# A change to a kernel

A Trainium2 kernel in raw Bass. Each change is traced through the code before it is run; then its result is given, and at the end why.

## The inputs

From the reference program:

~~~python
D_MODEL = 2048
BATCH = 1
SEQ = 256
DEPTH = 1
CHUNK = 64
MLSTM_HEADS = 8
MLSTM_WIDTH = D_MODEL
MLSTM_HEAD_DIM = MLSTM_WIDTH // MLSTM_HEADS
QK_CONV_WIDTH = 4
POOL_GROUPS = 4
POOL_WIDTH = D_MODEL // 2
POOL_GROUP_DIM = POOL_WIDTH // POOL_GROUPS
POOL_WINDOWS = (2, 4, 8, 16)
RMS_EPS = 1e-6
IN_SPLITS = (MLSTM_WIDTH, MLSTM_WIDTH, MLSTM_WIDTH, MLSTM_WIDTH, MLSTM_WIDTH,
             MLSTM_HEADS, MLSTM_HEADS, POOL_WIDTH, POOL_WIDTH, D_MODEL, D_MODEL)
IN_WIDTH = 5 * MLSTM_WIDTH + 2 * MLSTM_HEADS + 2 * POOL_WIDTH + 2 * D_MODEL
N_META = 16
D_MIX = D_MODEL
Q_BLOCK = 128
ROPE_THETA = 10000.0
A_HEADS = 8
A_QK_DIM = 64
A_V_DIM = 2 * A_QK_DIM
A_WIDTH = A_HEADS * A_V_DIM
B_HEADS = 8
B_Q_LORA = 512
B_KV_LORA = 256
B_NOPE = 128
B_ROPE = 64
B_V_DIM = 128
B_WIDTH = B_HEADS * B_V_DIM
A_Q_COLS = A_HEADS * 2 * A_QK_DIM
A_K_COLS = A_HEADS * 2 * A_QK_DIM
A_V_COLS = A_WIDTH
A_G_COLS = A_WIDTH
B_CQ_COLS = B_Q_LORA
B_CKV_COLS = B_KV_LORA
def setup_inputs(seed=0):
    out = dict(first_inputs(seed))
    for name, value in second_inputs(seed + 1).items():
        if name != "x":
            out[name + "_2"] = value
    return out
def setup_inputs(seed=0):
    import zlib
    import numpy as np
    out = dict(_drawn_inputs(seed))
    spreads = {}
    factors = {'mlstm_i_bias': 64.0,
     'qk_conv_b': 8.0,
     'mlstm_norm_w': 2.725,
     'attn_norm_w_2': 6.274,
     'diff_lambda_2': 2.871,
     'diff_subln_w_2': 32.357,
     'mla_q_norm_w_2': 8.0,
     'mla_kv_norm_w_2': 8.0,
     'final_norm_w_2': 8.195}
    for name, (base, spread) in spreads.items():
        noise = np.random.default_rng([zlib.crc32(name.encode()), seed]).standard_normal(out[name].shape)
        drawn = base * np.exp(spread * noise) if base else spread * noise
        out[name] = jnp.asarray(drawn.astype(out[name].dtype))
    for name, factor in factors.items():
        out[name] = (out[name] * factor).astype(out[name].dtype)
    return out
~~~

## The kernel

This version passes the check below. Parts that the changes do not touch are left out, as marked.

~~~python
import math
import numpy as np
import concourse.bass as bass
from concourse import mybir
F32 = mybir.dt.float32
F32R = mybir.dt.float32r
ACT = mybir.ActivationFunctionType
ALU = mybir.AluOpType
AX = mybir.AxisListType
P = 128
D = 2048
S = 256
META = 16
L2 = S + META
KC = D // P
TOK = S // P
H = 8
HD = D // H
VW = HD + 1
EPS = 1e-6
LAM0 = 0.8 - 0.6 * math.exp(-0.3 * 0)
# ... lines 22 to 48 left out
    at, out = 0, {}
# ... lines 50 to 63 left out
    out, last = [], []
# ... lines 65 to 69 left out
        last = of
# ... lines 71 to 80 left out
    at, out = 0, {}
# ... lines 82 to 85 left out
SMALL, SMALL_W = packed((
# ... lines 87 to 90 left out
CONST, CONST_W = packed((
    ("ones", 128), ("dmask", S), ("inv", 64), ("rel", KEYS),
    ("slope", 8), ("cos", L2), ("sin", L2), ("rot", 128)))
def build_program(nc, ctx, x, meta, w_stream, w_gates, pool_w, small_in, const_in, post_w, final_w, out):
# ... lines 95 to 97 left out
    R_X, R_C, R_Y, R_Z, R_V, R_T = 51200, 86016, 118784, 151872, 168576, 185024
    KB4 = 4096
    def sb(name, shape, dt, offset):
        return nc.alloc_sbuf_tensor_at(name, shape, dt, offset=BASE + offset)
# ... lines 102 to 111 left out
    def four(t, i):
        first, pitch = (0, S + RAMP[1]) if isinstance(i, int) and i == 0 else (i * 4 * S + RAMP[4], S)
        return t[:, bass.ds(first, 4 * pitch)].rearrange("p (c n) -> p c n", n=pitch)[:, :, 0:S]
# ... lines 115 to 123 left out
    vn = sb("vn", [P, TOK, H * VW], F32, R_V)
# ... lines 125 to 128 left out
    hn = sb("hn", [P, TOK, HD], F32, R_Z + 6656)
# ... lines 130 to 136 left out
    upad = sb("upad", [P, 4, META + S], F32, R_C)
# ... lines 138 to 140 left out
    poolw = sb("poolw", [P, 8, HD], F32, R_C + 17152)
# ... lines 142 to 145 left out
    const = sb("const", [P, CONST_W], F32, T3)
# ... lines 147 to 151 left out
    stat = sb("stat", [P, 144], F32, T4)
# ... lines 153 to 158 left out
    ak = sb("ak", [P, H, L2], F32, R_C + 8192)
    kn = sb("kn", [P, H, L2], F32, R_C + 16896)
# ... lines 161 to 166 stand in the diff
    qn = sb("qn", [P, H, S], F32, R_Y + 24576)
    ckvf = sb("ckvf", [P, 3, L2], F32, R_Z)
# ... lines 169 to 176 left out
    W1, W2_, W3 = R_T + 4352, R_T + 2 * 4352, R_T + 3 * 4352
    sbd = sb("sbd", [P, 2, KEYS], F32, W1)
# ... lines 179 to 185 stand in the diff
    ol = sb("ol", [P, KC, S], F32R, R_Z)
    yn = sb("yn", [P, TOK, D], F32, R_C)
    finalw = sb("finalw", [P, D], F32, R_C + 16384)
    x1r = sb("x1r", [P, TOK, D], F32, R_Y)
    ps = nc.alloc_psum_tensor("ps", [P, 8, 512], F32)
    def sm(name, a=0, n=None):
        lo, hi = SMALL[name]
        return small[:, lo + a:lo + a + (n or hi - lo - a)]
    def cn(name, a=0, n=None, p=P):
        lo, hi = CONST[name]
        return const[0:p, lo + a:lo + a + (n or hi - lo - a)]
    ident = sm("ident")
    r1row = const[:, CONST["dmask"][0]:CONST["dmask"][0] + L2]
# ... lines 199 to 202 left out
    on = sb("on", [P, TOK, D], F32, R_Z)
# ... lines 204 to 206 left out
    def sem(name):
        if name not in sems:
            sems[name] = ctx.enter_context(nc.semaphore(name))
        return sems[name]
# ... lines 211 to 220 left out
        at, outp = 0, {}
# ... lines 222 to 226 left out
    def pe_group(pe, n, frees, out_at, moving, tiles, tokens, ring=0, kcs=KC, cols=COLS, before=None,
                 chunk=lambda kc: kc, first_tile_early=False, like=None):
        hi, lo = moving
# ... lines 230 to 232 left out
        for k, turn_of in steps:
# ... lines 234 to 245 left out
            for c in range(SLOT_KC):
# ... lines 247 to 249 left out
                if tiles:
                    for m in turn_of:
# ... lines 252 to 255 left out
                        last = pe.matmul(o, lo(kc)[:, t], whr[:, c, 0:cols], start=False, stop=z)
                else:
                    two = tokens.stop - tokens.start <= S
                    for j in range(cols // P):
                        f = slice(j * P, (j + 1) * P)
# ... lines 261 to 264 left out
                        pe.matmul(out_at(j), whr[:, c, f], lo(kc)[:, tokens], start=False, stop=False,
# ... lines 266 to 272 left out
    def turned_chunk(c):
        bank = (4, 6, 2, 4)[c // 4] + c % 4 // 2
        return ps[:, bank, (c % 2) * S:(c % 2) * S + S]
# ... lines 276 to 280 left out
        return ps[:, 2 * parity:2 * parity + 2, :].rearrange("p b (j s) -> p (b j) s", j=2)
    s_x, s_small, s_const, s_wg = [sem("x_in0"), sem("x_in1")], sem("small_in"), sem("const_in"), sem("wg_in")
# ... lines 283 to 290 stand in the diff
    s_head_denominator, s_head_squares, s_head_mean, s_head_rstd, s_head_normed, s_head_turned, s_head_kept = (sem("head_denominator"), sem("head_squares"), sem("head_mean"),
                                                     sem("head_rstd"), sem("head_normed"), sem("head_turned"),
# ... lines 293 to 304 left out
    s_xkept, s_x1_squares, s_x1_mean, s_x1_rstd, s_x2_turned, s_x2_high, s_x2_low = (
# ... lines 306 to 309 left out
        sem("ckv_squares"), sem("ckv_sums"), sem("ckv_mean"), sem("ckv_rstd"), sem("ckv_diagonal"),
        sem("ckv_spread"), sem("kr_rotated"), sem("ckv_low"), sem("kpe_done"))
# ... lines 312 to 319 stand in the diff
        "sums_d", "squares", "mean", "rstd", "scale", "normed_d", "back_d", "out_d", "turned_m", "kept_m",
        "sums_m", "inverse_m", "normed_m", "back_m", "out_m")}
# ... lines 322 to 328 stand in the diff
        sp.dma_start(xn[:, 0, :], x[0:P, :]).then_inc(s_x[0], 16)
        sp.dma_start(small[:, :], small_in).then_inc(s_small, 16)
# ... lines 331 to 334 left out
        sp.dma_start(const[:, :], const_in).then_inc(s_const, 16)
        with sp.Fori(1, SLOTS // RING) as i:
            for r in range(RING):
                sp.wait_ge(split_done, i * RING + (r - RING + 1))
                sp.dma_start(raw[r][:, :, :], w_stream[bass.ds(i * RING + r, 1), :, :, :].rearrange(
# ... lines 340 to 348 left out
        sp.wait_ge(s_xkept, 16)
        sp.wait_ge(s_out, 4 * 16)
    @block.tensor
    def _(pe):
# ... lines 353 to 363 left out
        def groups(name, i, moving, token_kinds=(), before=None):
# ... lines 365 to 369 left out
            for j, kind in enumerate(kinds):
                by_token = kind in token_kinds
                pe_group(pe, FIRST[name] + i * per + off,
                         [(psum_free[j % 2], FIRST_G[name] // 2 + i * (len(kinds) // 2) + j // 2, 0)],
                         whole_bank(2 * (j % 2)) if by_token else half_bank(j % 2), moving[kind],
                         [slice(m * P, (m + 1) * P) for m in range(TOK)] if by_token else None, slice(0, S),
# ... lines 376 to 396 left out
        pe.wait_ge(s_gate_bound, 1)
# ... lines 398 to 400 left out
        last.then_inc(s_gate_turned, 1)
        def scores_of(h):
            pe.wait_ge(s_head_keys, h + 1)
            wait(pe, s_head_weights, h)
            for st in range(TOK):
                w = S - st * P
                for dt in range(2):
                    last = pe.matmul(ps[:, 5, st * S:st * S + w], kst[:, dt, st * P:(st + 1) * P],
                                     qk[:, bass.ds(h * 2 + dt, 1), st * P:S].rearrange("p o s -> p (o s)"),
                                     start=dt == 0, stop=dt == 1)
            last.then_inc(s_head_scores, 1)
        def sums_of(h):
            pe.wait_ge(s_head_weights, h + 1)
            wait(pe, s_head_normed, h)
            for t, st in ((0, 0), (1, 0), (1, 1)):
                lhs = pt[:, t * P:(t + 1) * P] if st == 0 else pt[:, S:S + P]
                last = pe.matmul(ps[:, 6 + t, 0:VW], lhs, vn[:, st, bass.ds(h * VW, VW)],
# ... lines 418 to 426 left out
        def head(i, j, k):
            g = i * 2 + j
            if k == 0:
                if not isinstance(g, int) or g >= 2:
                    turn_of(g - 2)
# ... lines 432 to 438 stand in the diff
        with pe.Fori(2, 4) as i:
            groups("OZ", i, {"o": X, "z": X}, before=lambda j, kind, k: head(i, j, k))
# ... lines 441 to 485 left out
        xtok = [slice(META, META + P), slice(META + P, L2)]
        pe.wait_ge(psum_free[0], uses[0])
        pe.wait_ge(s_meta_kept, 1)
        by_feature(xr, s_x1, s_x2_turned, [(0, 0), (0, 1), (1, 0)], 4)
        def x2_there(k):
            if k == 1:
                pe.wait_ge(psum_free[1], uses[1])
                pe.wait_ge(s_x2_low, 2)
                by_feature(xr, s_x1, s_x2_turned, [(1, 1), (0, 2), (1, 2)], 4)
            if k == 2:
                by_feature(xr, s_x1, s_x2_turned, [(0, 3), (1, 3)], 4)
# ... lines 497 to 508 left out
        pe_group(pe, n + GROUP, [(psum_free[1], uses[1], 0)], whole_bank(2, L2), X2, None, slice(0, L2), cols=384)
# ... lines 510 to 540 left out
        for stage in ("AK", "AV"):
            for j in range(2):
                pe_group(pe, FIRST[stage] + j * GROUP, both(), whole_bank(0, L2), X2, None, slice(0, L2),
                         before=lambda k: second(stage, j, k))
                used(0, 1)
        for j in range(2):
            pe_group(pe, FIRST["AQ"] + j * GROUP, [(psum_free[j], uses[j], 0)], half_bank(j), X2, None,
                     slice(META, L2), before=lambda k: second("AQ", j, k))
            used(j)
        n = FIRST["UQ"]
        for j in range(3):
            pe_group(pe, n, [(psum_free[j % 2], uses[j % 2], 0)], half_bank(j % 2), (plain(cqh), plain(cql)), None, slice(0, S),
# ... lines 553 to 556 left out
        for j in range(2):
            pe_group(pe, n, both(), whole_bank(0, L2), (plain(ckh), plain(ckl)), None, slice(0, L2), kcs=2, ring=n % RING)
            used(0, 1)
            n += 1
            if j == 0:
                pe.wait_ge(s_qpr, 1)
# ... lines 563 to 566 left out
                last.then_inc(s_qpm, 1)
        for j in range(2):
            pe_group(pe, n, both(), whole_bank(0), (plain(ckh), plain(ckl)), [slice(t * P, (t + 1) * P) for t in range(3)], None,
# ... lines 570 to 572 left out
        def scores(p, odd):
            pe.wait_ge(pair["queries"], p * 4 + 4)
            for c in range(2):
                for t, (lo, w) in enumerate(((0, K0), (K0, L2))):
# ... lines 577 to 587 stand in the diff
            for at, lo in ((0, 0), (P, K0), (2 * P, K0 + P)):
                turn(ps[:, 5, at:at + P], w[:, lo:lo + P])
            for at, lo in ((0, P), (P, K0 + 2 * P)):
                last = turn(ps[0:META, 6, at:at + P], w[:, lo:lo + META])
            last.then_inc(s, 1)
# ... lines 593 to 602 stand in the diff
            last.then_inc(s, 1)
        def quarter(p, k, odd):
            first = p if isinstance(p, int) else 2
            here = not isinstance(p, int) or p < H
            if k == 0:
                if first >= 1:
                    pe.wait_ge(pair["kept_m"], p)
                    weighted(6, vbn, p - 1, pair["sums_m"])
                if here:
                    if first < 1:
                        pe.wait_ge(s_qp, 1)
                    else:
                        pe.wait_ge(pair["max_m"], p)
                    scores(p, odd)
# ... lines 617 to 626 left out
            if k == 3 and here:
# ... lines 628 to 630 left out
                weighted(7, avn, p, pair["sums_d"])
                pe.wait_ge(pair["exp_m"], p + 1)
                turned(pm[odd], pair["turned_m"])
        def gate_group(q):
            pe_group(pe, FIRST["G"] + q * GROUP, [(s_gsum, q, 0)] if not isinstance(q, int) or q else [],
                     half_bank(0), X2, None, slice(META, L2), ring=FIRST["G"] % RING, like=FIRST["G"] + GROUP,
# ... lines 637 to 643 left out
        for j in range(4):
# ... lines 645 to 649 left out
            pe_group(pe, FIRST["W2"] + j * GROUP, [(s_y_summed, 2 * (j - 1), 0)] if j >= 2 else [(s_gsum, 4, 0) if j else (pair["max_m"], H, 0)],
                     whole_bank(2 * (1 - j % 2)), (plain(oh), plain(ol)), [slice(0, P), slice(P, S)], None,
# ... lines 652 to 654 left out
        for at, (name, kinds, times) in enumerate(STAGES):
# ... lines 656 to 694 left out
    def _(act):
        def drain():
            act.drain()
        def split(n, r, layout):
            act.wait_ge(raw_in[r], 16 * slot_turn(n, r) + 16)
            wait(act, slots_done, n - RING + 1)
            act.activation(slot_view(wh_at[r], layout), raw[r][:, :, :], ACT.Copy).then_inc(wh_done, 1)
# ... lines 702 to 706 left out
        def high_parts(hi, b, name, s):
            for p in range(2 * b, 2 * b + 2):
                for c in (2 * p, 2 * p + 1):
                    last = act.activation(hi(c), turned_chunk(c), ACT.Copy,
# ... lines 711 to 726 left out
        def evac(kind, k, i, j, done):
            if kind == "qk":
                q = i * 2 + j
                if k == 0:
                    act.wait_ge(slots_done, done)
                    wait(act, s_qk, q)
                    for jj in range(4):
                        last = act.activation(
                            work[0][:, jj, :], banks(j)[:, jj, :], ACT.Identity,
                            bias=small[:, bass.ds(SMALL["conv_b"][0] + q * 4 + jj, 1)],
                            scale=small[:, bass.ds(SMALL["conv_w"][0] + q * 16 + 4 * jj + 3, 1)])
# ... lines 738 to 741 left out
            if kind == "v" and k == 0:
                act.wait_ge(slots_done, done)
                q = i * 2 + j
                for m in range(TOK):
                    last = act.activation(
                        vn[:, m, 2 * q * VW:2 * (q + 1) * VW].rearrange("p (h d) -> p h d", h=2)[:, :, 0:HD],
                        ps[:, 2 * j + m, :].rearrange("p (h d) -> p h d", h=2), ACT.Copy)
# ... lines 749 to 756 left out
                act.wait_ge(slots_done, done)
                act.activation(work[1][:, :, :], banks(1), ACT.Sigmoid).then_inc(s_z_sigmoid, 1)
# ... lines 759 to 765 stand in the diff
                act.wait_ge(slots_done, done)
                act.wait_ge(s_y, 5)
# ... lines 768 to 790 left out
            if kind == "cq" and k == 0:
                act.wait_ge(slots_done, done)
                act.wait_ge(s_x1_rstd, 1)
                for m in range(TOK):
                    act.activation(cqn[:, m, :], ps[:, m, :], ACT.Copy, scale=stat[:, 28 + m:29 + m])
# ... lines 796 to 800 left out
            if kind == "uk" and k == 0:
                act.wait_ge(slots_done, done)
                for b in range(2):
                    act.activation(kn[:, 4 * j + 2 * b:4 * j + 2 * b + 2, :], ps[:, 2 * b:2 * b + 2, 0:L2], ACT.Copy)
                    act.drain().then_inc(psum_free[b], 1)
            if kind == "uq" and k == 0:
                act.wait_ge(slots_done, done)
                act.activation(qn[:, 4 * j:4 * j + 4, :], banks(j), ACT.Copy).then_inc(psum_free[j], 1)
            if kind == "ur" and k == 0:
                act.wait_ge(slots_done, done)
                act.activation(work[1][:, :, :], banks(0), ACT.Copy)
                act.drain().then_inc(psum_free[0], 1)
                act.sem_inc(s_qpr, 1)
# ... lines 814 to 819 stand in the diff
                act.drain().then_inc(psum_free[1], 1)
            if kind == "g" and k == (1 if isinstance(i, int) and i == 3 else 3):
                act.wait_ge(s_gsum, i + 1)
                wait(act, s_gate, i)
                act.activation(work[0][:, :, :], gates[:, bass.ds(i * 4, 4), :], ACT.Sigmoid).then_inc(s_gs, 1)
# ... lines 825 to 831 left out
        def quarter(p, k, odd, late):
            first = p if isinstance(p, int) else 2
            here = not isinstance(p, int) or p < H
            b, b1 = 64 + 40 * odd, 64 + 40 * (1 - odd)
# ... lines 836 to 842 stand in the diff
                    act.wait_ge(pair["scale"], p)
                    for m in range(TOK):
                        act.activation(ond[:, m, :], ps[:, 7, m * P:(m + 1) * P], ACT.Copy,
# ... lines 846 to 849 left out
                    for m in range(TOK):
                        act.activation(onm[:, m, :], ps[:, 6, m * P:(m + 1) * P], ACT.Copy,
                                       scale=stat[:, b1 + 32 + m:b1 + 33 + m])
                    act.drain().then_inc(pair["normed_m"], 1)
                if here and late:
                    act.wait_ge(pair["max_d"], p + 1)
                    exps([(sbd[:, c, lo:lo + w], stat[:, b + 4 + 2 * t + c:b + 5 + 2 * t + c],
                           stat[:, b + 8 + 2 * t + c:b + 9 + 2 * t + c], 0.125)
                          for t, (lo, w) in enumerate(((0, K0), (K0, L2))) for c in range(2)], p, pair["exp_d"])
            if k == 2 and here and late:
                act.wait_ge(pair["max_m"], p + 1)
                exps([(pm[odd][:, lo:lo + w], stat[:, b + 28 + t:b + 29 + t], stat[:, b + 30 + t:b + 31 + t],
                       MLA_SCALE) for t, (lo, w) in enumerate(((0, K0), (K0, L2)))], p, pair["exp_m"])
# ... lines 863 to 876 left out
        def attend(kind, k, i, j):
# ... lines 878 to 887 left out
            if kind == "ak" and j == 0 and k == 3:
                act.wait_ge(s_l1, 1)
                act.activation(stat[:, 40:42], stat[:, 40:42], ACT.Exp).then_inc(s_l2, 1)
# ... lines 891 to 894 left out
            if kind == "qk" and isinstance(i, int) and j == 0 and k == 4:
                act.wait_ge(s_wg, 16)
                act.activation(wgh[:, :, :], wg[:, :, :], ACT.Copy).then_inc(s_wgh, 1)
            if kind == "v" and i == 1 and j == 0 and k == 2:
# ... lines 899 to 904 left out
                act.activation(rows[:, 1, :], rows[:, 1, :], ACT.Ln, bias=1.0).then_inc(s_gate_log, 1)
            if kind == "v" and i == 1 and j == 0 and k == 5:
                act.wait_ge(s_gate_scanned, 1)
                act.activation(rows[:, 2, :], rows[:, 2, :], ACT.Exp, scale=-1.0).then_inc(s_gate_bound, 1)
# ... lines 909 to 924 left out
        def head_kept(h, j, ys):
            act.wait_ge(s_head_turned, h + 1)
            act.wait_ge(s_y, ys)
            act.activation(work[3][:, 2 * j:2 * j + 2, :],
                           ps[:, 4, :].rearrange("p (a s) -> p a s", a=2), ACT.Copy).then_inc(s_head_kept, 1)
        def head_squares(h):
            act.wait_ge(s_head_denominator, h + 1)
            for m in range(TOK):
                act.activation(hn[:, m, :], ps[:, 6 + m, 0:HD], ACT.Square,
                               scale=stat[:, 2 + m:3 + m], accum_out=stat[:, 4 + m:5 + m])
            act.drain().then_inc(s_head_squares, 1)
        def x1_squares(c):
            m, q = c // 2, slice(c % 2 * 1024, c % 2 * 1024 + 1024)
# ... lines 938 to 941 left out
        def x2_high_parts(b):
            act.wait_ge(s_x2_turned, b + 1)
# ... lines 944 to 958 left out
        def attend_late(kind, k, i, j):
# ... lines 960 to 963 left out
            if kind == "g" and isinstance(i, int) and i == 3 or kind == "w2" and i == 0 and j == 0:
                for turn, b in enumerate(OUT_ORDER):
                    if (kind, k) == HIGH_AT[turn]:
                        act.wait_ge(s_out_gated, turn + 1)
                        act.activation(oh[:, 4 * b:4 * b + 4, :], gates[:, 4 * b:4 * b + 4, :], ACT.Copy).then_inc(
# ... lines 969 to 973 left out
    def _(dve):
        tt, ts, stt = dve.tensor_tensor, dve.tensor_scalar, dve.scalar_tensor_tensor
        def drain():
            dve.drain()
# ... lines 978 to 982 left out
        for m in range(TOK):
            dve.wait_ge(s_x_squares, m + 1)
            ts(stat[:, m:m + 1], stat[:, m:m + 1], 1.0 / D, EPS, ALU.mult, ALU.add).then_inc(s_x_mean, 1)
            dve.wait_ge(s_rstd, m + 1)
            for q in (slice(0, D // 2), slice(D // 2, D)):
                ts(xn[:, m, q], xn[:, m, q], stat[:, 2 + m:3 + m], None, ALU.mult).then_inc(s_x_normed, 1)
        split(0, 0, LAYOUTS[0])
        def low_parts(lo, hi, b, name, s_high, s):
            for p in range(2 * b, 2 * b + 2):
                dve.wait_ge(s_high, p + 1)
                for c in (2 * p, 2 * p + 1):
                    last = stt(out=lo(c), in0=turned_chunk(c), scalar=sm(name, c, 1),
# ... lines 995 to 1000 left out
        def split_high_low(hi, lo, src, s):
            dve.tensor_copy(hi, src)
            drain()
            tt(lo, src, hi.bitcast(F32), ALU.subtract).then_inc(s, 1)
        def y_sum(q, m):
            c = slice(q * COLS, (q + 1) * COLS)
            tt(yn[:, m, c], ps[:, 2 * (1 - q % 2) + m, :], x1r[:, m, c], ALU.add).then_inc(s_y_summed, 1)
        def evac(kind, k, i, j, done):
            if kind == "qk":
# ... lines 1010 to 1023 left out
                if k == 4:
                    dve.wait_ge(s_conv_sigmoid, q + 1)
                    tt(qk[:, bass.ds(q * 4, 4), :], work[0][:, :, :], work[1][:, :, :], ALU.mult).then_inc(s_qk, 1)
# ... lines 1027 to 1083 left out
            if kind == "pb":
# ... lines 1085 to 1089 left out
                if k == 1:
                    tt(work[2][:, :, :], work[2][:, :, :], work[3][:, :, :], ALU.add)
                    drain()
                if k == 2:
                    split_high_low(mh[:, bass.ds(i * 4, 4), :], ml[:, bass.ds(i * 4, 4), :], work[2][:, :, :], s_merged)
                    drain()
            if kind == "wo" and k == 1:
# ... lines 1097 to 1099 left out
                c = slice(q * COLS, (q + 1) * COLS)
                tt(on[:, :, c], ps[:, 2 * j:2 * j + 2, :],
                   postw[:, c].unsqueeze(1).to_broadcast([P, TOK, COLS]), ALU.mult).then_inc(psum_free[j], 1)
            if kind == "cq":
                if k == 3:
                    dve.wait_ge(s_cqs, 1)
                    ts(stat[:, 36:38], stat[:, 36:38], 1.0 / COLS, EPS, ALU.mult, ALU.add).then_inc(s_cqm, 1)
                if k == 5:
                    dve.wait_ge(s_cqr, 1)
                    for m in range(TOK):
                        ts(cqn[:, m, :], cqn[:, m, :], stat[:, 38 + m:39 + m], None, ALU.mult)
# ... lines 1111 to 1126 left out
            if kind == "g" and k == 0:
                dve.wait_ge(slots_done, done)
                tt(gates[:, bass.ds(i * 4, 4), :], banks(0), r1_over(4, META), ALU.mult).then_inc(s_gsum, 1)
            if kind == "g" and k == (2 if isinstance(i, int) and i == 3 else 4):
                dve.wait_ge(s_gs, i + 1)
                g = gates[:, bass.ds(i * 4, 4), :]
# ... lines 1133 to 1139 left out
        def quarter(p, k, odd, late):
            first = p if isinstance(p, int) else 2
            here = not isinstance(p, int) or p < H
            b, b1 = 64 + 40 * odd, 64 + 40 * (1 - odd)
            segs = ((0, K0), (K0, L2))
            if k == 0 and not late:
# ... lines 1146 to 1149 left out
                if here:
                    dve.wait_ge(pair["scores_d"], p + 1)
                    for c in range(2):
                        stt(out=sbd[:, c, :], in0=cn("rel"), scalar=const[:, bass.ds(CONST["slope"][0] + p, 1)],
                            in1=ps[:, 2 + c, 0:KEYS], op0=ALU.mult, op1=ALU.add)
                    drain()
                    for t, (lo, w) in enumerate(segs):
                        dve.tensor_reduce(stat[:, b + 2 * t:b + 2 * t + 2], sbd[:, :, lo:lo + w], AX.X, ALU.max)
                    drain()
                    ts(stat[:, b + 4:b + 8], stat[:, b:b + 4], -0.125, None, ALU.mult).then_inc(pair["max_d"], 1)
            if k == 1 and not late:
                if here:
# ... lines 1162 to 1168 left out
                    for t, (lo, w) in enumerate(segs):
                        stt(out=wmix[:, lo:lo + w], in0=sbd[:, 1, lo:lo + w], scalar=stat[:, b + 16 + t:b + 17 + t],
                            in1=sbd[:, 0, lo:lo + w], op0=ALU.mult, op1=ALU.add)
                    dve.drain().then_inc(pair["mix"], 1)
                if first >= 1:
                    dve.wait_ge(pair["back_m"], p)
                    dve.tensor_copy(oall[:, bass.ds(p + H - 1, 1), :].rearrange("p o s -> p (o s)"),
                                    ps[:, 6, 0:S]).then_inc(pair["out_m"], 1)
                    dve.wait_ge(pair["back_d"], p)
                    ts(oall[:, bass.ds(p - 1, 1), :].rearrange("p o s -> p (o s)"), ps[:, 7, 0:S], sm("subln"), 0.8,
                       ALU.mult, ALU.mult).then_inc(pair["out_d"], 1)
            if k == 1 and late:
                if here:
                    dve.wait_ge(pair["scores_m"], p + 1)
                    stt(out=pm[odd][:, :], in0=cn("rel"), scalar=1e29, in1=ps[:, 4, 0:KEYS], op0=ALU.add,
                        op1=ALU.min)
                    drain()
                    for t, (lo, w) in enumerate(segs):
                        dve.tensor_reduce(stat[:, b + 26 + t:b + 27 + t], pm[odd][:, lo:lo + w], AX.X, ALU.max)
                    drain()
                    ts(stat[:, b + 28:b + 30], stat[:, b + 26:b + 28], -MLA_SCALE, None, ALU.mult).then_inc(
                        pair["max_m"], 1)
            if k == 3 and here and not late:
# ... lines 1192 to 1194 left out
                ts(stat[:, b + 20:b + 22], stat[:, b + 18:b + 20], 1.0 / P, EPS, ALU.mult, ALU.add).then_inc(
                    pair["mean"], 1)
        def attend(kind, k, i, j):
            if kind == "cq" and k in (1, 2):
                x2_low_parts(k + 1)
            if kind == "cq" and k == 4:
                dve.wait_ge(s_x1_squares, 4)
                for m in range(TOK):
                    ts(stat[:, 26 + m:27 + m], stat[:, 44 + 2 * m:45 + 2 * m], stat[:, 45 + 2 * m:46 + 2 * m], EPS,
                       ALU.add, ALU.add)
                dve.drain().then_inc(s_x1_mean, 1)
            if kind == "cq" and k == 6:
                dve.wait_ge(s_x1_rstd, 1)
                for m in range(TOK):
                    ts(diagk[:, m * P:(m + 1) * P], ident, stat[:, 28 + m:29 + m], None, ALU.mult)
# ... lines 1210 to 1215 left out
            if kind == "wo" and j == 0:
                if i == 0 and k == 6:
                    dve.wait_ge(s_meta_squares, 1)
                    ts(stat[0:META, 24:25], stat[0:META, 24:25], 1.0 / D, EPS, ALU.mult, ALU.add).then_inc(s_meta_mean, 1)
                if i == 1 and k == 0:
                    dve.wait_ge(s_meta_rstd, 1)
                    ts(metan[:, :], metan[:, :], stat[0:META, 25:26], None, ALU.mult).then_inc(s_meta_normed, 1)
# ... lines 1223 to 1230 left out
            if kind == "ak" and j == 0 and k == 1:
# ... lines 1232 to 1235 left out
                dve.tensor_reduce(stat[:, 40:42], lt, AX.X, ALU.add).then_inc(s_l1, 1)
            if kind == "ak" and j == 0 and k == 7:
# ... lines 1238 to 1244 stand in the diff
            if kind == "ak" and j == 0 and k == 5:
                dve.wait_ge(s_ckr, 1)
                for m, (t, w) in enumerate(((0, P), (P, P), (2 * P, META))):
                    ts(diagk[:, t:t + w], ident[:, P - w:P], stat[:, 33 + m:34 + m], None, ALU.mult)
                dve.drain().then_inc(s_ckd, 1)
            if kind == "ak" and j == 1 and k == 1:
# ... lines 1251 to 1256 left out
                for c in range(2):
                    dve.tensor_copy(ckh[:, c, 0:L2], f[c])
                    for t in (ckh, ckl):
                        ts(t[:, c, L2:KVP], ident[:, 0:KVP - L2], 0.0, None, ALU.mult)
# ... lines 1261 to 1264 left out
            if kind == "av" and j == 0 and k == 5:
# ... lines 1266 to 1268 left out
                tt(kpe[:, :], ckvf[:, 2, :], cn("cos"), ALU.mult)
                drain()
                tt(kpe[:, :], kpe[:, :], f, ALU.add).then_inc(s_kpe, 1)
# ... lines 1272 to 1278 left out
            if kind == "aq" and k == 5:
                dve.wait_ge(s_avm, j + 1)
# ... lines 1281 to 1286 stand in the diff
            if kind == "uk" and j == 1 and k == 0:
                dve.wait_ge(s_qpm, 1)
# ... lines 1289 to 1291 left out
                tt(qp[:, :, :], work[1][:, :, :], cn("cos", META, S).unsqueeze(1).to_broadcast(wide), ALU.mult)
                drain()
                tt(qp[:, :, :], qp[:, :, :], work[2][:, :, :], ALU.add).then_inc(s_qp, 1)
# ... lines 1295 to 1298 left out
            if kind == "g" and isinstance(i, int) and i == 3 or kind == "w2" and i == 0 and j == 0:
                for turn, b in enumerate(OUT_ORDER):
                    if (kind, k) == LOW_AT[turn]:
                        c = slice(4 * b, 4 * b + 4)
# ... lines 1303 to 1312 left out
            if kind == "v" and i == 1 and j == 0 and k == 3:
                dve.wait_ge(s_gate_log, 1)
                ts(rows[:, 2, :], rows[:, 5, :], sm("fbias")[0:H, :], 0.0, ALU.add, ALU.min)
# ... lines 1316 to 1320 left out
                dve.tensor_tensor_scan(rows[:, 3, :], rows[:, 5, :], rows[:, 2, :], 0.0, ALU.add, ALU.add)
# ... lines 1322 to 1324 left out
                dve.tensor_tensor_scan(rows[:, 1, :], rows[:, 5, :], rows[:, 4, :], 0.0, ALU.add, ALU.max)
                drain()
                tt(rows[:, 2, :], rows[:, 3, :], rows[:, 1, :], ALU.add)
                ts(rows[:, 0, :], rows[:, 1, :], -1.0, None, ALU.mult)
# ... lines 1329 to 1335 stand in the diff
                if k == 1:
                    dve.wait_ge(s_head_scores, h + 1)
                    dve.wait_ge(s_bound_in, h * 16 + 16)
                    for st in range(TOK):
                        w = S - st * P
                        stt(out=darg[:, st * S:st * S + w], in0=mrow[:, st * P:S],
                            scalar=stat[:, bass.ds(h + 32 + 8 * st, 1)], in1=cn("dmask", 0, w),
                            op0=ALU.add, op1=ALU.min)
                    dve.drain().then_inc(s_head_exponent, 1)
                if k == 2:
                    dve.wait_ge(s_head_decay, h + 1)
                    wait(dve, s_head_sums, h)
                    stt(out=pt[:, :], in0=ps[:, 5, 0:384], scalar=HD ** -0.5, in1=dmat[:, :],
# ... lines 1349 to 1357 left out
        def head_divided(h, k):
            if k == 4:
                dve.wait_ge(s_head_sums, h + 1)
                for m in range(TOK):
                    stt(out=stat[:, m:m + 1], in0=ps[:, 6 + m, HD:VW], scalar=-1.0,
                        in1=stat[:, bass.ds(h + 48 + 8 * m, 1)], op0=ALU.mult, op1=ALU.max)
                drain()
                tt(stat[:, 0:2].unsqueeze(2), stat[:, 0:2].unsqueeze(2), ps[:, 6:8, HD:VW], ALU.max)
                drain()
                dve.reciprocal(stat[:, 2:4], stat[:, 0:2]).then_inc(s_head_denominator, 1)
            if k == 5:
                dve.wait_ge(s_head_squares, h + 1)
                ts(stat[:, 6:8], stat[:, 4:6], 1.0 / HD, EPS, ALU.mult, ALU.add).then_inc(s_head_mean, 1)
            if k == 6:
# ... lines 1372 to 1374 left out
                for m in range(TOK):
                    ts(hn[:, m, :], ps[:, 6 + m, 0:HD], stat[:, 10 + m:11 + m], None, ALU.mult)
# ... lines 1377 to 1386 left out
        def row_mean(m, s):
            dve.tensor_reduce(stat[:, 20 + m:21 + m], stat[:, 12 + 4 * m:16 + 4 * m], AX.X, ALU.add)
            drain()
            ts(stat[:, 20 + m:21 + m], stat[:, 20 + m:21 + m], 1.0 / D, EPS, ALU.mult, ALU.add).then_inc(s, 1)
        def x2_low_parts(b):
            low_parts(plain(x2l[:, :, META:L2]), plain(x2h[:, :, META:L2]), b, "attn_norm", s_x2_high, s_x2_low)
        def between():
            c3 = slice(3 * COLS, D)
# ... lines 1395 to 1402 left out
            def x1_rows(m, pieces):
                dve.wait_ge(s_out_rstd, m + 1)
                for q in pieces:
                    c = slice(q * COLS, (q + 1) * COLS)
                    stt(out=xr[:, m, c], in0=on[:, m, c], scalar=stat[:, 22 + m:23 + m], in1=xr[:, m, c],
                        op0=ALU.mult, op1=ALU.add).then_inc(s_x1, 1)
# ... lines 1409 to 1420 left out
        def attend_late(kind, k, i, j):
# ... lines 1422 to 1425 left out
            if kind == "g" and isinstance(i, int) and i == 3 or kind == "w2" and i == 0 and j == 0:
                for turn, b in enumerate(OUT_ORDER):
                    c = slice(4 * b, 4 * b + 4)
# ... lines 1429 to 1432 left out
        for m in range(TOK):
# ... lines 1434 to 1442 left out
            for q in (slice(0, D // 2), slice(D // 2, D)):
                stt(out=yn[:, m, q], in0=yn[:, m, q], scalar=stat[:, 22 + m:23 + m], in1=finalw[:, q],
# ... lines 1445 to 1451 stand in the diff
            pool.wait_ge(s_x_mean, m + 1)
            pool.tensor_tensor(stat[:, 2 + m:3 + m], stat[:, m:m + 1], half[:, 0:1], ALU.pow).then_inc(s_rstd, 1)
        def set_down(h):
            pool.tensor_copy(kst[:, :, :], qk[:, bass.ds(h * 2 + KC, 2), :]).then_inc(s_head_keys, 1)
            wait(pool, s_head_exponent, h)
            pool.dma_start(mrow[:, :], mrow_dram[bass.ds(h, 1), :].to_broadcast([P, S])).then_inc(s_bound_in, 16)
# ... lines 1458 to 1460 left out
        pool.wait_ge(s_gate_scanned, 1)
# ... lines 1462 to 1468 left out
        with pool.Fori(1, H - 1) as h:
            pool.wait_ge(s_head_scores, h + 1)
# ... lines 1471 to 1477 stand in the diff
        pool.dma_start(metan[:, :], meta).then_inc(s_meta, 16)
        pool.wait_ge(slots_done, FIRST["WO"])
# ... lines 1480 to 1486 left out
            pool.tensor_tensor(stat[:, 22 + m:23 + m], stat[:, 20 + m:21 + m], half[:, 0:1], ALU.pow).then_inc(s_out_rstd, 1)
        pool.wait_ge(s_x1, 8)
# ... lines 1489 to 1494 stand in the diff
        pool.wait_ge(s_ckm, 1)
        pool.tensor_tensor(stat[:, 33:36], stat[:, 30:33], const3, ALU.pow).then_inc(s_ckr, 1)
        def set_queries(p):
            pool.tensor_copy(qst[1][:, :], qn[:, bass.ds(p, 1), :].rearrange("p o s -> p (o s)")).then_inc(
                pair["queries"], 1)
            pool.drain()
            for b in range(2):
                r = slice(64 * b, 64 * b + 64)
# ... lines 1503 to 1510 stand in the diff
            pool.wait_ge(pair["mean"], p + 1)
            pool.tensor_tensor(stat[:, b + 22:b + 24], stat[:, b + 20:b + 22], half, ALU.pow).then_inc(pair["rstd"], 1)
# ... lines 1513 to 1533 stand in the diff
        pair_rstd(H - 1, 1)
# ... lines 1535 to 1539 left out
def small_array(v):
    a = np.zeros((P, SMALL_W), np.float32)
    def put(name, m):
        lo, hi = SMALL[name]
        a[:m.shape[0], lo:hi] = m
# ... lines 1545 to 1564 left out
def const_array():
    a = np.zeros((P, CONST_W), np.float32)
    def put(name, m):
        lo, hi = CONST[name]
        a[:m.shape[0], lo:hi] = m
# ... lines 1570 to 1572 left out
    seen = np.where(key <= tok, 0.0, far)
# ... lines 1574 to 1584 left out
    put("cos", np.tile(np.cos(ang), (4, 1)))
# ... lines 1586 to 1621 left out
def kernel(**v):
# ... lines 1623 to 1627 left out
    arrays = {
# ... lines 1629 to 1632 left out
        "pool_w": np.ascontiguousarray(v["pool_w"].reshape(4, 2, P, HD).transpose(2, 0, 1, 3).reshape(P, 8, HD)),
        "small": small_array(v),
        "const": const_array(),
# ... lines 1636 to 1646 left out
~~~

## The check

Each version is built for the chip and then run in the instruction-level simulator with its race detector on. The run must end, and the outputs must be finite and agree with the reference within bounds. A version can fail by a data race, a semaphore race, a deadlock, NaN or inf, wrong values, a read of memory that it has not written, or a refusal by the build. The simulator fills memory that was never written with NaN and refuses most reads of bytes that still belong to an earlier tile.

## Change 1, to the kernel above

~~~diff
--- before.py
+++ after.py
@@ -161,6 +161,7 @@
     qp = sb("qp", [P, H // 2, S], F32, R_C + 25600)
     qst = [sb(f"qst{b}", [P, S], F32, R_C + 29696 + 1024 * b) for b in range(3)]
     kpe = sb("kpe", [P, L2], F32, T4 + 576)
+    qrot = [qst[2], const[:, CONST["cos"][0]:CONST["cos"][0] + S]]
     qhalf = [qst[0], small[:, slice(*SMALL["lambda"])]]
     avn = sb("avn", [P, 3, H * P], F32, R_Y)
     vbn = sb("vbn", [P, 3, H * P], F32, R_Y + 12288)
@@ -179,7 +180,7 @@
     ond = sb("ond", [P, TOK, P], F32, W1 + 3328)
     wmix = sb("wmix", [P, KEYS], F32, W2_)
     wt = sb("wt", [P, 384], F32, W2_ + 1664)
-    wts = sb("wts", [META, S], F32, W2_ + 3200)
+    wts = sb("wts", [P, S], F32, W2_ + 3200)
     pm = [sb(f"pm{b}", [P, KEYS], F32, W3 + 1664 * b) for b in range(2)]
     onm = sb("onm", [P, TOK, P], F32, W3 + 3328)
     oh = sb("oh", [P, KC, S], F32R, R_V)
@@ -283,8 +284,8 @@
     s_x_squares, s_x_mean, s_rstd, s_x_normed = sem("x_squares"), sem("x_mean"), sem("x_rstd"), sem("x_normed")
     s_x_turned, s_x_high, s_x_low = sem("x_turned"), sem("x_high"), sem("x_low")
     s_wgh, s_wgl, s_gate_sums, s_gate_rows = sem("gate_w_high"), sem("gate_w_low"), sem("gate_sums"), sem("gate_rows")
-    s_gate_log, s_gate_scanned, s_gate_bound, s_gate_turned, s_gate_columns = (sem("gate_log"), sem("gate_scanned"), sem("gate_bound"),
-                                          sem("gate_turned"), sem("gate_columns"))
+    s_gate_log, s_gate_scanned, s_gate_bound, s_gate_turned = (sem("gate_log"), sem("gate_scanned"), sem("gate_bound"),
+                                          sem("gate_turned"))
     s_conv_first, s_conv, s_conv_sigmoid, s_qk = sem("conv_first"), sem("conv_done"), sem("conv_sigmoid"), sem("qk_done")
     s_head_keys, s_head_scores, s_head_exponent, s_head_decay, s_head_weights, s_head_sums = (sem("head_keys"), sem("head_scores"), sem("head_exponent"),
                                              sem("head_decay"), sem("head_weights"), sem("head_sums"))
@@ -312,8 +313,7 @@
     s_cqs, s_cqm, s_cqr, s_cqn, s_cqt, s_cql = (sem("cq_squares"), sem("cq_mean"), sem("cq_rstd"),
                                                 sem("cq_normed"), sem("cq_turned"), sem("cq_low"))
     s_avt, s_avm, s_avn = sem("av_kept"), sem("av_turned"), sem("av_done")
-    s_qpr, s_qpm, s_qp, s_l1, s_l2, s_lam = (sem("qp_raw"), sem("qp_rotated"), sem("qp_done"), sem("lambda_sums"), sem("lambda_exp"),
-                                                   sem("lambda_done"))
+    s_qpr, s_qpm, s_qp, s_l1, s_l2 = (sem("qp_raw"), sem("qp_rotated"), sem("qp_done"), sem("lambda_sums"), sem("lambda_exp"))
     s_gsum, s_gs, s_gate = sem("gate_summed"), sem("gate_sigmoid"), sem("gate_done")
     pair = {name: sem("pair_" + name) for name in (
         "queries", "scores_d", "scores_m", "max_d", "exp_d", "mix", "max_m", "exp_m", "turned_d", "kept_d",
@@ -322,7 +322,8 @@
     s_out_gated, s_out_high, s_out_low, s_final_w_in, s_x1_back, s_y_summed, s_y_squares, s_y_mean, s_y_rstd, s_y_scaled = (
         sem("out_gated"), sem("out_high"), sem("out_low"), sem("final_w_in"), sem("x1_back"), sem("y_summed"),
         sem("y_squares"), sem("y_mean"), sem("y_rstd"), sem("y_scaled"))
-    s_one, s_pad = sem("vn_ones"), sem("pad_zeroed")
+    s_set = sem("pool_memsets")
+    ONES_SET, PAD_SET, KEYS_SET = 1, 2, 3
     block = ctx.enter_context(nc.Block())
     @block.sync
     def _(sp):
@@ -432,7 +433,7 @@
                 if not isinstance(g, int) or g >= 1:
                     sums_of(g - 1)
                 scores_of(g)
-        pe.wait_ge(s_one, 1)
+        pe.wait_ge(s_set, ONES_SET)
         pe.wait_ge(s_const, 16)
         groups("OZ", 0, {"o": X, "z": X}, before=lambda j, kind, k: head(0, j, k))
         groups("OZ", 1, {"o": X, "z": X}, before=lambda j, kind, k: head(1, j, k))
@@ -577,11 +578,10 @@
                     last = pe.matmul(ps[:, 2 + c, lo:lo + w], qhalf[c][:, t * P:(t + 1) * P],
                                      ak[:, bass.ds(p, 1), 0:w].rearrange("p o s -> p (o s)"), start=True, stop=True)
             last.then_inc(pair["scores_d"], 1)
-            r = slice(64 * odd, 64 * odd + 64)
             for t, (lo, w) in enumerate(((0, K0), (K0, L2))):
                 pe.matmul(ps[:, 4, lo:lo + w], qst[1][:, t * P:(t + 1) * P],
                           kn[:, bass.ds(p, 1), 0:w].rearrange("p o s -> p (o s)"), start=True, stop=False)
-                last = pe.matmul(ps[:, 4, lo:lo + w], qst[2][r, t * P:(t + 1) * P], kpe[r, 0:w],
+                last = pe.matmul(ps[:, 4, lo:lo + w], qrot[odd][:, t * P:(t + 1) * P], kpe[:, 0:w],
                                  start=False, stop=True)
             last.then_inc(pair["scores_m"], 1)
         def turned(w, s):
@@ -593,10 +593,10 @@
         def weighted(bank, v, h, s):
             hc = bass.ds(h * P, P)
             pe.matmul(ps[:, bank, 0:P], wt[:, 0:P], v[:, 0, hc], start=True, stop=False)
-            pe.matmul(ps[:, bank, 0:P], wts[:, 0:P], v[0:META, 1, hc], start=False, stop=True)
+            pe.matmul(ps[:, bank, 0:P], wts[:, 0:P], v[:, 1, hc], start=False, stop=True)
             pe.matmul(ps[:, bank, P:2 * P], wt[:, P:2 * P], v[:, 0, hc], start=True, stop=False)
             pe.matmul(ps[:, bank, P:2 * P], wt[:, 2 * P:3 * P], v[:, 1, hc], start=False, stop=False)
-            pe.matmul(ps[:, bank, P:2 * P], wts[:, P:2 * P], v[0:META, 2, hc], start=False, stop=True).then_inc(s, 1)
+            pe.matmul(ps[:, bank, P:2 * P], wts[:, P:2 * P], v[:, 2, hc], start=False, stop=True).then_inc(s, 1)
         def back(bank, o, s):
             for m in range(TOK):
                 last = turn(ps[:, bank, m * P:(m + 1) * P], o[:, m, :])
@@ -759,7 +759,7 @@
             if kind == "u" and k == 0:
                 act.wait_ge(slots_done, done)
                 wait(act, s_pool, i)
-                act.wait_ge(s_pad, 1)
+                act.wait_ge(s_set, PAD_SET)
                 act.activation(upad[:, :, META:META + S], banks(0), ACT.Copy).then_inc(s_u_kept, 1)
                 act.drain().then_inc(psum_free[0], 1)
             if kind == "zb" and k == 0:
@@ -814,6 +814,7 @@
             if kind == "uv" and k == 0:
                 act.wait_ge(slots_done, done)
                 c = slice((j - 2) * COLS, (j - 1) * COLS)
+                act.wait_ge(s_set, KEYS_SET)
                 act.activation(vbn[:, 0:2, c], ps[:, 0:2, :], ACT.Copy)
                 act.drain().then_inc(psum_free[0], 1)
                 act.activation(vbn[0:META, 2, c], ps[0:META, 2, :], ACT.Copy)
@@ -836,7 +837,7 @@
             def keep(s, t):
                 act.wait_ge(t, p + 1)
                 act.activation(wt[:, :], ps[:, 5, 0:384], ACT.Copy)
-                act.activation(wts[:, :], ps[0:META, 6, 0:S], ACT.Copy)
+                act.activation(wts[0:META, :], ps[0:META, 6, 0:S], ACT.Copy)
                 act.drain().then_inc(s, 1)
             if k == 0:
                 if first >= 1 and not late:
@@ -1238,7 +1239,7 @@
                 dve.wait_ge(s_l2, 1)
                 tt(stat[:, 42:43], stat[:, 41:42], stat[:, 40:41], ALU.subtract)
                 drain()
-                ts(stat[:, 42:43], stat[:, 42:43], -LAM0, None, ALU.add).then_inc(s_lam, 1)
+                ts(stat[:, 42:43], stat[:, 42:43], -LAM0, None, ALU.add)
             if kind == "ak" and j == 0 and k == 3:
                 dve.wait_ge(s_cksum, 1)
                 ts(stat[:, 30:33], ps[:, 5, 0:3], 1.0 / S, EPS, ALU.mult, ALU.add).then_inc(s_ckm, 1)
@@ -1281,6 +1282,7 @@
                 if j == 0:
                     dve.wait_ge(s_xkept, 16)
                 c = slice(j * COLS, (j + 1) * COLS)
+                dve.wait_ge(s_set, KEYS_SET)
                 dve.tensor_copy(avn[:, 0:2, c], ps[:, 4:6, :])
                 dve.tensor_copy(avn[0:META, 2, c], ps[0:META, 6, :])
                 dve.drain().then_inc(s_avn, 1)
@@ -1329,7 +1331,7 @@
                 dve.drain().then_inc(s_gate_scanned, 1)
             if kind == "o" and isinstance(i, int) and i == 0 and k == 0:
                 dve.wait_ge(s_gate_turned, 1)
-                dve.tensor_copy(stat[:, 32:64], ps[:, 6, 0:32]).then_inc(s_gate_columns, 1)
+                dve.tensor_copy(stat[:, 32:64], ps[:, 6, 0:32])
                 drain()
             if kind in ("o", "z"):
                 h = i * 2 + j
@@ -1445,7 +1447,7 @@
                     op0=ALU.mult, op1=ALU.mult).then_inc(s_y_scaled, 1)
     @block.gpsimd
     def _(pool):
-        pool.memset(vn[:, :, :].rearrange("p m (h d) -> p m h d", h=H)[:, :, :, HD:VW], 1.0).then_inc(s_one, 1)
+        pool.memset(vn[:, :, :].rearrange("p m (h d) -> p m h d", h=H)[:, :, :, HD:VW], 1.0).then_inc(s_set, 1)
         half = sm("half", 0, 2)
         pool.wait_ge(s_small, 16)
         for m in range(TOK):
@@ -1471,7 +1473,7 @@
             set_down(h + 1)
             rstd(h - 1)
         pool.wait_ge(s_head_scores, H)
-        pool.memset(upad[:, :, 0:META], 0.0).then_inc(s_pad, 1)
+        pool.memset(upad[:, :, 0:META], 0.0).then_inc(s_set, 1)
         pool.dma_start(poolw[:, :, :], pool_w).then_inc(s_pool_w_in, 16)
         rstd(H - 2)
         rstd(H - 1)
@@ -1489,6 +1491,11 @@
         pool.dma_start(x1_dram, xr[:, :, :]).then_inc(s_xkept, 16)
         pool.wait_ge(s_x1_mean, 1)
         pool.tensor_tensor(stat[:, 28:30], stat[:, 26:28], half, ALU.pow).then_inc(s_x1_rstd, 1)
+        pool.wait_ge(s_x2_turned, 4)
+        pool.wait_ge(s_xkept, 16)
+        for v in (avn, vbn):
+            pool.memset(v[:, 2, :], 0.0)
+        pool.drain().then_inc(s_set, 1)
         const3 = sm("half", 0, 3)
         pool.wait_ge(s_cqm, 1)
         pool.tensor_tensor(stat[:, 38:40], stat[:, 36:38], half, ALU.pow).then_inc(s_cqr, 1)
@@ -1503,8 +1510,9 @@
                 pool.tensor_copy(qhalf[b][r, :], aq[r, bass.ds(p, 1), :].rearrange("p o s -> p (o s)")).then_inc(
                     pair["queries"], 1)
             pool.drain()
-        def set_rotated(t):
-            pool.tensor_copy(qst[2][:, :], qp[:, bass.ds(t, 1), :].rearrange("p o s -> p (o s)")).then_inc(
+        def set_rotated(t, odd):
+            r = slice(64 * odd, 64 * odd + 64)
+            pool.tensor_copy(qrot[odd][r, :], qp[r, bass.ds(t, 1), :].rearrange("p o s -> p (o s)")).then_inc(
                 pair["queries"], 1)
         def pair_rstd(p, odd):
             b = 64 + 40 * odd
@@ -1513,21 +1521,25 @@
         pool.wait_ge(s_qp, 1)
         pool.memset(qhalf[0][64:P, :], 0.0)
         pool.memset(qhalf[1][0:64, :], 0.0)
+        pool.memset(qrot[0][64:P, :], 0.0)
+        pool.memset(qrot[1][0:64, :], 0.0)
+        pool.drain()
+        pool.memset(wts[:, :], 0.0)
         pool.drain()
         set_queries(0)
-        set_rotated(0)
+        set_rotated(0, 0)
         with pool.Fori(0, H // 2 - 1) as q:
             pool.wait_ge(pair["scores_m"], q * 2 + 1)
             set_queries(q * 2 + 1)
-            set_rotated(q)
+            set_rotated(q, 1)
             pair_rstd(q * 2, 0)
             pool.wait_ge(pair["scores_m"], q * 2 + 2)
             set_queries(q * 2 + 2)
-            set_rotated(q + 1)
+            set_rotated(q + 1, 0)
             pair_rstd(q * 2 + 1, 1)
         pool.wait_ge(pair["scores_m"], H - 1)
         set_queries(H - 1)
-        set_rotated(H // 2 - 1)
+        set_rotated(H // 2 - 1, 1)
         pair_rstd(H - 2, 0)
         pool.wait_ge(pair["scores_m"], H)
         pool.dma_start(finalw[:, :], final_w).then_inc(s_final_w_in, 16)
~~~

### Trace

1. The diff, hunk by hunk.
- `qrot`: new list of `qst[2]` and the first S columns of `cos` in `const`.
- `wts` grows from [16, 256] to [128, 256] at `W2_ + 3200`.
- `s_gate_columns` and `s_lam` are dropped with their increments; `s_one` and `s_pad` become `s_set`, thresholds 1, 2, 3.
- PE waits on `s_set` 1; the rotary matmul into bank 4 reads `qrot[odd]` and `kpe` on 128 partitions; `weighted` reads `wts` and `v[:, 1]`, `v[:, 2]` on 128 partitions.
- ScalarE: waits on `s_set` 2 ("u") and 3 ("uv"); `keep` writes `wts[0:META]`.
- VectorE: waits on `s_set` 3 before its `avn` copies.
- GpSimd: two increments renamed; new waits and memsets of `avn[:, 2]`, `vbn[:, 2]` with a third increment; `set_rotated` copies 64 partitions; new memsets of the `qrot` halves and of `wts`.

2. Dropped semaphores. No printed line waits on `s_lam` or `s_gate_columns`, and the diff removes no wait. The `drain()` after the `stat[:, 32:64]` copy stays. The printed code does not show the reader of `stat[:, 42:43]`; it runs on a later stage and lies in lines left out.

3. Can different increments meet one `s_set` wait? All three come from GpSimd. Increment 1 rides on the `vn` memset. PE waits for 1 before "OZ" 0, which produces `s_head_scores`, and increment 2 follows `pool.wait_ge(s_head_scores, H)`, so value 1 is reached and consumed first. Increment 3 follows `wait_ge(s_x1, 8)`, which needs layer 1 to finish, past the "u" evacuation that waited for 2. Each threshold has one increment that can meet it.

4. Deadlock on `KEYS_SET`? GpSimd waits for `s_x2_turned` 4 and `s_xkept` 16. The `by_feature` calls into `s_x2_turned` sit in `x2_there` at k = 1, 2 of an early group, and `x2_high_parts(b)` waits for `b + 1` with `x2_low_parts` up to b = 3, so 4 is reached. These turns need `s_x1`, `psum_free[1]` and `s_x2_low`, none from GpSimd's later work. `s_xkept` comes from GpSimd's own DMA, already issued. The `s_x1_rstd` increment precedes the new waits. The waiters ("aq" k = 5, "uv") come later, so no cycle forms.

5. Memset of `avn[:, 2]` (R_Y + 8192 to 12288) and `vbn[:, 2]` (R_Y + 20480 to 24576). The VectorE wait `s_xkept` before its `avn` copy indicates that `xr` shares this region; its allocation is left out. Its DMA read is closed by `s_xkept` 16, the PE turns by `s_x2_turned` 4, and the squares by `s_x1_mean`, which follows `s_x1_squares` 4. The copies into rows 0:16 follow `s_set` 3, raised on a drain after both memsets. Rows 16:128 of `v[:, 2]` are thus 0.

6. Values in `weighted`. `wts` rows 16:128 are 0 and `keep` rewrites only rows 0:16. `v[:, 1]` holds finite values on all rows from `avn[:, 0:2]` and `vbn[:, 0:2]`; `v[:, 2]` is zero below row 16. The extra rows add 0. PE reads `wts` after `kept_m` or its twin, downstream of `queries`, which is raised after the memset and `pool.drain()`. The first `keep` write lies on the same chain.

7. Bytes of `wts`. 3200 + 1024 = 4224, under the 4352 pitch, so it stays below W3. The bytes are unchanged; only partitions 16:128 are added.

8. Who used those bytes before the `wts` memset? W1 to W3 step by 4352 from R_T, which matches the `work` buffers; the allocation is left out. If `work[2]` sits at W2_, its last printed reader is the add that raises `s_qp`, and the memset follows `pool.wait_ge(s_qp, 1)`. `work[0]`, used by the gate sigmoid during the pairs, is a different buffer. This hazard is closed by the `s_qp` wait.

9. `qrot[1]` overwrites `cos` columns 0:256. Readers are `kpe = ckvf * cn("cos")` at "av" and `qp = work[1] * cn("cos", META, S)` at "uk". The second is followed by `drain()` and then the add that raises `s_qp`. The `kpe` product precedes that drain on VectorE's FIFO queue. The first GpSimd write comes after `s_qp` 1. The left-out lines 1289 to 1291 precede that drain too. `slope` ends where `cos` begins, and `sin` starts at column 272 of `cos`; `r1row` spans `dmask` and `inv`. None overlaps. The DMA fill of `const` was awaited long before. The view is fp32 in SBUF, a legal stationary operand, [128, 128] per t.

10. Pair loop by hand.
- p = 0: `set_rotated(0, 0)` writes `qrot[0][0:64]` from `qp[0:64, 0]`; rows 64:128 are zeroed.
- q = 0: after `scores_m` 1, p = 1 writes `qrot[1][64:128]` from `qp[64:128, 0]`; after 2, p = 2 writes `qrot[0][0:64]` from slot 1.
- q = 2: p = 5 takes slot 2 odd, p = 6 slot 3 even.
- p = 7: slot 3, odd, after `scores_m` 7.
This matches the old `r = 64 * odd` on slot p // 2. Each pair still adds 1 + 2 + 1 = 4 to `queries`, so `p * 4 + 4` holds. Each overwrite follows the `scores_m` that covers the previous read of that buffer.

11. GpSimd neighbours. The Trainium skill's "GPSIMD Engine Reference" warns that consecutive Pool instructions do not order the cores. The memsets and later copies touch disjoint partitions, with drains between them, and each copy keeps its partitions.

12. `kpe[:, 0:w]` on 128 rows. `tt(kpe[:, :], ckvf[:, 2, :], cn("cos"))` writes all 128 partitions, and the old code read rows 0:64 for even and 64:128 for odd pairs, so both halves are written and finite. The zero half of `qrot` cancels the other half. Bank 4 flags are unchanged: the t = 0 group closes before t = 1 starts. Both matmuls now use the full array, so no two row tiles write the bank.

13. Weighing. No fault is certain and none is traced to a failure. The riskiest new accesses are the write over `cos`, closed by `pool.wait_ge(s_qp, 1)` after VectorE's `drain()`, and the `v[:, 2]` memsets over older bytes, closed by the `s_x2_turned` and `s_xkept` waits as far as printed. A residual race with an unprinted reader remains possible. The version is expected to pass.

Verdict before the run: it passes the check (chance of passing: 77 in 100).

### Result

The version failed with a data race.

~~~text
RaceCondition: Serialization hazard (Pool instruction with Q7 core 0 reading SBUF partitions 64-79 then Pool instruction with Q7 core 4 reading SBUF partitions 64-79): the earlier instruction is Pool instruction #60 and engine Pool is only synchronized with Pool instructions through #59 when the current instruction issues; two Q7 cores both reading, or both writing, the same 16 SBUF partitions at the same time can corrupt data and hang the Pool engine (seen on trn2 hardware). Make the Pool engine wait for the earlier instruction's completion before it issues the current one.
Earlier instruction:
I-13276 :  PL TensorCopy out=[dt.float32@const_93_set+99688:[[1544, 64], [1, 256]]] in=[dt.float32@qp_107_set:R[Pool_tmp_13283][[1024, 64], [1, 256]]]  update:S[pair_queries]++1
Current instruction:
I-13286 :  PL TensorTensor wait:S[pair_mean]>=R[Pool_tmp_13254] out=[dt.float32@stat_98_set+86:[[144, 128], [1, 2]]] in=[dt.float32@stat_98_set+84:[[144, 128], [1, 2]], dt.float32@small_92_set+481:[[613, 128], [1, 2]]] op=AluOpType.pow  update:S[pair_rstd]++1
~~~

## Trying a fix

The earlier instruction, Pool #60, is the `qrot[1]` copy in `set_rotated(q, 1)`: output and `qp` input cover 64 partitions, and core 0 reads 64-79, because cores are counted from the operand's start partition. The current one is the `pow` in `pair_rstd`, which starts at partition 0, so core 4 reads 64-79. The drain ending `set_queries` synchronizes only through #59. `pair["mean"]` for pair p does not depend on the query copy for p + 1, so that wait cannot order them. The change set this off with `r = slice(64 * odd, 64 * odd + 64)`; the old copy started at 0. Pool must finish the copy before the `pow`. A drain inside `set_rotated` supplies that for the loop and for the same slip after `set_rotated(H // 2 - 1, 1)`.

~~~diff
--- before.py
+++ after.py
@@ -1515,4 +1515,5 @@
             pool.tensor_copy(qrot[odd][r, :], qp[r, bass.ds(t, 1), :].rearrange("p o s -> p (o s)")).then_inc(
                 pair["queries"], 1)
+            pool.drain()
         def pair_rstd(p, odd):
             b = 64 + 40 * odd
~~~

Each rotary copy now completes before the next Pool instruction, so both `pow` calls after odd copies are safe. The half copies inside `set_queries` already stand between drains, and in the new half memsets each group of 16 partitions is written by one core only, before their own drain. The drain adds no increment, byte or cross-engine wait: `queries` still gains 4 per pair. What remains is a fault later in the pair loop or in the tail, such as an unprinted reader of the overwritten `cos` columns; that seems unlikely. Chance of passing: 90 in 100.

The patched version passed the check.

The run confirms the cause and that the pair loop and the tail then hold up in the check; the patched version was not run on a chip. The patch cures the fault. It also drains after even copies, which start at partition 0 and share the split of the `pow`, so the rule asks for no drain there. In the loop the full `qst[1]` copy follows the `pow` with no drain between the two; both start at partition 0, so it needs none. A drain in `pair_rstd` before the `pow` would close both odd cases as well.

## Why change 1 failed

The message gives the rule that decides the case: two Q7 cores must not both read, or both write, the same 16 partitions at once, here even in different tensors. Before the change `set_rotated` copied `qst[2][:, :]` on 128 partitions, so each core kept its partitions. On trn2 the hazard has been seen to corrupt data and hang the engine; whether the cores meet depends on timing.

The trace in hindsight. Step 11 went wrong: "The memsets and later copies touch disjoint partitions, with drains between them, and each copy keeps its partitions." It assumed that equal partitions on input and output mean a fixed Q7 core. "Disjoint partitions" holds for the two halves of one tensor, but the `wts` memset covers all 128 partitions, and the rule counts partitions across tensors. "With drains between them" holds before `set_rotated`, not after it.

The printed code showed the contrast. `set_queries` copies `qhalf[b][r, :]` with `r = slice(64 * b, 64 * b + 64)` and has `pool.drain()` before and after those half copies. The new `set_rotated` takes the same kind of slice and ends without a drain. Step 10 ran the loop for `scores_m` and `queries` but skipped the `pair_rstd` calls, so it never asked whether `pair["mean"]` follows the copy. Step 13 listed the write over `cos`, which is this copy, as a risk but took it as closed by the `s_qp` wait before it; the fault lay with the `pow` after it.

The byte and semaphore counts in steps 5, 7 and 10 recount correctly. Step 4 has a slip that does not change its conclusion: it puts the `by_feature` calls into `s_x2_turned` in `x2_there`, but the first printed one stands before that function, after waits on `psum_free[0]` and `s_meta_kept`. The patched version keeps the new waits and ended.

To carry over. When a change gives a GpSimd instruction an operand with another start partition, check the Pool instructions before and after it that no drain or completion wait separates from it. Where another Q7 core also reads, or also writes, the same 16 partitions in one of them, the later instruction must be ordered after the earlier one's completion, by a drain or a wait, even if the tensors differ.
